# Start-up vector loads moved to the SP queue, the last dense-FFN step peeled and interleaved on PE/ACT/DVE, MoE result split pulled into the unit loop, and separate banks for the two final scatters

A Trainium2 kernel in raw Bass, reviewed for correctness before it was run.

## The reference

~~~python
import math
import jax, jax.numpy as jnp
from jax import lax
import numpy as np
D_MODEL = 1024
BATCH = 1
SEQ = 256
DEPTH = 2
N_SELF = DEPTH // 2
N_CROSS = DEPTH - N_SELF
N_DENSE = (DEPTH + 1) // 2
N_MOE = DEPTH // 2
CONV_WIDTH = 3
N_HEADS = 16
HEAD_DIM = D_MODEL // N_HEADS
BLOCK_Q = 128
D_FF = 2816
D_FF_EXPERT = 2816
N_EXPERTS = 8
TOP_K = 2
RMS_EPS = 1e-6
kernel_name = "yoco_shortconv_stickbreaking_moe"
def rms_norm(x, g):
    xf = x.astype(jnp.float32)
    y = xf * lax.rsqrt(jnp.mean(xf * xf, axis=-1, keepdims=True) + RMS_EPS)
    return (y * g.astype(jnp.float32)).astype(x.dtype)
def swiglu(h, w_gu, w_down):
    gate, up = jnp.split(h @ w_gu, 2, axis=-1)
    return (jax.nn.silu(gate) * up) @ w_down
def short_conv_mixer(h, w_in, conv_w, w_out):
    c_gate, val, b_gate = jnp.split(h @ w_in, 3, axis=-1)
    u = c_gate * val
    conv = lax.conv_general_dilated(
        u, conv_w[:, None, :].astype(u.dtype), window_strides=(1,),
        padding=[(CONV_WIDTH - 1, 0)], dimension_numbers=('NWC', 'WIO', 'NWC'),
        feature_group_count=D_MODEL)
    return (b_gate * conv) @ w_out
def stick_breaking_attention(q, k, v):
    seq = q.shape[1]
    scale = 1.0 / math.sqrt(HEAD_DIM)
    outs = []
    for blk in range(seq // BLOCK_Q):
        t0 = blk * BLOCK_Q
        t1 = t0 + BLOCK_Q
        qb = q[:, t0:t1].astype(jnp.float32)
        kb = k[:, :t1].astype(jnp.float32)
        vb = v[:, :t1]
        z = jnp.einsum('bqhd,bshd->bhqs', qb, kb) * scale
        t_idx = t0 + jnp.arange(BLOCK_Q)[:, None]
        s_idx = jnp.arange(t1)[None, :]
        causal = s_idx < t_idx
        log_1m_beta = jnp.where(causal, jax.nn.log_sigmoid(-z), 0.0)
        suffix = lax.cumsum(log_1m_beta, axis=3, reverse=True) - log_1m_beta
        attn = jnp.where(causal, jnp.exp(jax.nn.log_sigmoid(z) + suffix), 0.0)
        outs.append(jnp.einsum('bhqs,bshd->bqhd', attn.astype(vb.dtype), vb))
    return jnp.concatenate(outs, axis=1)
def moe_swiglu(h, w_router, w_gu, w_down):
    logits = (h @ w_router).astype(jnp.float32)
    top_val, top_idx = lax.top_k(logits, TOP_K)
    top_w = jax.nn.softmax(top_val, axis=-1)
    gates = jnp.sum(jax.nn.one_hot(top_idx, N_EXPERTS, dtype=jnp.float32) * top_w[..., None], axis=1)
    y = jnp.zeros_like(h)
    for e in range(N_EXPERTS):
        y = y + gates[:, e:e + 1].astype(h.dtype) * swiglu(h, w_gu[e], w_down[e])
    return y
def setup_inputs(seed: int = 0) -> dict:
    key = jax.random.key(seed)
    ks = jax.random.split(key, 16)
    f32 = jnp.float32
    d = D_MODEL
    def nrm(k, shape, fan_in):
        return jax.random.normal(k, shape, f32) * (fan_in ** -0.5)
    def gain(k, shape):
        return 1.0 + 0.02 * jax.random.normal(k, shape, f32)
    return {
        "x": jax.random.normal(ks[0], (BATCH, SEQ, d), f32),
        "g_mix": gain(ks[1], (DEPTH, d)),
        "g_ffn": gain(ks[2], (DEPTH, d)),
        "g_final": gain(ks[3], (d,)),
        "a_w_in": nrm(ks[4], (N_SELF, d, 3 * d), d),
        "a_conv_w": nrm(ks[5], (N_SELF, CONV_WIDTH, d), CONV_WIDTH),
        "a_w_out": nrm(ks[6], (N_SELF, d, d), d),
        "g_kv": gain(ks[7], (d,)),
        "w_kv": nrm(ks[8], (d, 2 * d), d),
        "b_w_q": nrm(ks[9], (N_CROSS, d, d), d),
        "b_w_o": nrm(ks[10], (N_CROSS, d, d), d),
        "ffn_w_gu": nrm(ks[11], (N_DENSE, d, 2 * D_FF), d),
        "ffn_w_down": nrm(ks[12], (N_DENSE, D_FF, d), D_FF),
        "moe_w_router": nrm(ks[13], (N_MOE, d, N_EXPERTS), d),
        "moe_w_gu": nrm(ks[14], (N_MOE, N_EXPERTS, d, 2 * D_FF_EXPERT), d),
        "moe_w_down": nrm(ks[15], (N_MOE, N_EXPERTS, D_FF_EXPERT, d), D_FF_EXPERT),
    }
def reference(x, g_mix, g_ffn, g_final, a_w_in, a_conv_w, a_w_out, g_kv, w_kv,
              b_w_q, b_w_o, ffn_w_gu, ffn_w_down, moe_w_router, moe_w_gu, moe_w_down):
    bsz, seq, d = x.shape
    k_shared = None
    v_shared = None
    for i in range(DEPTH):
        if i < N_SELF:
            h = rms_norm(x, g_mix[i])
            x = x + short_conv_mixer(h, a_w_in[i], a_conv_w[i], a_w_out[i])
        else:
            if i == N_SELF:
                kv = rms_norm(x, g_kv) @ w_kv
                k_shared, v_shared = jnp.split(kv, 2, axis=-1)
                k_shared = k_shared.reshape(bsz, seq, N_HEADS, HEAD_DIM)
                v_shared = v_shared.reshape(bsz, seq, N_HEADS, HEAD_DIM)
            j = i - N_SELF
            h = rms_norm(x, g_mix[i])
            q = (h @ b_w_q[j]).reshape(bsz, seq, N_HEADS, HEAD_DIM)
            o = stick_breaking_attention(q, k_shared, v_shared).reshape(bsz, seq, d)
            x = x + o @ b_w_o[j]
        h = rms_norm(x, g_ffn[i])
        if i % 2 == 0:
            x = x + swiglu(h, ffn_w_gu[i // 2], ffn_w_down[i // 2])
        else:
            m = i // 2
            y = moe_swiglu(h.reshape(bsz * seq, d), moe_w_router[m], moe_w_gu[m], moe_w_down[m])
            x = x + y.reshape(bsz, seq, d)
    return rms_norm(x, g_final)
_drawn_inputs = setup_inputs
def setup_inputs(seed=0):
    import zlib
    import numpy as np
    out = dict(_drawn_inputs(seed))
    spreads = {}
    factors = {}
    for name, (base, spread) in spreads.items():
        noise = np.random.default_rng([zlib.crc32(name.encode()), seed]).standard_normal(out[name].shape)
        drawn = base * np.exp(spread * noise) if base else spread * noise
        out[name] = __import__('jax').numpy.asarray(drawn.astype(out[name].dtype))
    for name, factor in factors.items():
        out[name] = (out[name] * factor).astype(out[name].dtype)
    return out
~~~

## The kernel before

This version passed the check below.

Parts that the change does not touch are left out, as marked.

~~~python
from contextlib import ExitStack
import concourse.bass as bass
from concourse import mybir
F32 = mybir.dt.float32
F32R = mybir.dt.float32r
I32 = mybir.dt.int32
ALU = mybir.AluOpType
ACT = mybir.ActivationFunctionType
AX = mybir.AxisListType
P = 128
SEQ = 256
D = 1024
KT = D // P
TT = SEQ // P
F = 2816
FC = 256
STEPS = F // FC
NH = 16
HD = D // NH
NE = 8
EPS = 1e-6
UNIT = 2048
HALF = UNIT // 2
RAW = 11
SPLIT = 6
CONV = 3
MAX_ITEMS = NE + 3
U_WIN = 0
U_WOUT = U_WIN + 12
U_FFN = U_WOUT + 4
U_V = U_FFN + 3 * STEPS
U_K = U_V + 4
U_Q = U_K + 4
U_WO = U_Q + 4
U_MOE = U_WO + 4
ITEM_UNITS = 3 * STEPS
SLOTS_STATIC = {
# ... lines 38 to 45 left out
SLOTS_MOE = (0, 1, 6, 7, 8, 9, 10, 2, 3, 4, 5)
# ... lines 47 to 55 left out
ITEM_ORDER = [("gu", 0, 0), ("gu", 0, 1)]
# ... lines 57 to 59 left out
ACT_FFN = TT * STEPS
TR_NORMS = 4 * 4
HT_NORMS = 5 * 4
FIRST_QUARTERS = (0, 2, 1, 3)
Z_BANK = [4, 6, 2, 4, 6, 2, 4, 6]
SCATTER_STEP = (0, 2)
ONEHOT_T_STEP = 4
ONEHOT_STEP = 5
GATHER_STEP = 7
GATHER_T_STEP = 9
# ... lines 70 to 76 left out
def trunk(nc, x_in, g_mix, g_ffn, g_final, w_in, conv_w, w_out, g_kv, w_kv, w_q, w_o,
          ffn_gu, ffn_down, w_router, moe_gu, moe_down, out):
    with ExitStack() as ctx:
        def sb(name, shape, dt=F32):
            return ctx.enter_context(nc.sbuf_tensor(name, shape, dt))
        def sem(name):
            return ctx.enter_context(nc.semaphore(name))
# ... lines 84 to 143 left out
        ATT = 7 * UNIT
# ... lines 145 to 166 left out
        ps = ctx.enter_context(nc.psum_tensor("ps", [P, 8, 512], F32))
        GAIN = {"mix0": 0, "mix1": 8, "ffn0": 16, "ffn1": 24, "kv": 32}
        TAP = 40
# ... lines 170 to 212 left out
        def _(sp):
            def load(u, src, reg=0, units=0):
                s = slot_of(u)
                prev = u - RAW if u >= U_MOE + RAW or units == ITEM_UNITS else prev_on_slot(u)
                if prev is not None:
                    sp.wait_ge(lo_done, lin(reg, 2 * units, 2 * prev + 2))
                if len(src.shape) == 4:
                    dst = slot(s).rearrange("p (k g n) -> p k g n", g=2, n=FC)
                    for g in range(2):
                        sp.dma_start(dst[:, :, g, :], src[:, :, g, :]).then_inc(raw_in[s], 16)
                else:
                    n = src.shape[1]
                    dst = slot(s).rearrange("p (k n) -> p k n", k=n)
                    for g in range(2):
                        part = slice(g * n // 2, (g + 1) * n // 2)
                        sp.dma_start(dst[:, part, :], src[:, part, :]).then_inc(raw_in[s], 16)
            for t in range(TT):
                sp.dma_start(x[:, t], x_in[0, t * P:(t + 1) * P, :]).then_inc(x_in_s, 16)
            sp.wait_ge(vec_in, 64)
            for c in range(3):
                load(U_WIN + c, cols_src(w_in[0], c * D))
            with sp.Fori(0, 3) as r:
                for c in range(3):
                    load(U_WIN + 3 + c, cols_src(w_in[0], r * 256 + (c * D + 256)), r, 3)
            for k in range(4):
                load(U_WOUT + k, rows_src(w_out[0], k))
            sp.dma_start(rw[:, :, :], w_router[0].rearrange("(k p) e -> p k e", p=P)).then_inc(rw_in, 16)
            load(U_FFN, gu_src(ffn_gu[0], 0, 0))
            load(U_FFN + 1, gu_src(ffn_gu[0], 0, 1))
# ... lines 242 to 255 left out
            for k in range(4):
                load(U_WO + k, rows_src(w_o[0], k))
            def item(gu_w, down_w, i, order=ITEM_ORDER, first=False):
                for n, (kind, j, part) in enumerate(order):
                    if first and n < RAW and slot_of(U_MOE + n) == 6:
                        sp.wait_ge(lo_done, 2 * (U_WO + 3) + 2)
                        sp.dma_start(g_row, g_ffn[1:2, :].to_broadcast([P, D])).then_inc(gr_in, 16)
                        sp.wait_ge(ol_done, 4)
                    if first and slot_of(U_MOE + n) == 5 and n < RAW:
                        sp.wait_ge(gx_done, TT)
                    load(U_MOE + n, gu_src(gu_w, j, part) if kind == "gu" else rows_src(down_w, j),
                         0 if first else i, 0 if first else ITEM_UNITS)
            item(moe_gu[0, 0], moe_down[0, 0], 0, first=True)
            with sp.Fori(1, NE) as i:
                item(moe_gu[0][i], moe_down[0][i], i)
            sp.wait_ge(tbl_done, 1)
            items = sp.value_load(table_i[0:1, 0:1], min_val=NE, max_val=MAX_ITEMS)
            with sp.If(items > NE):
# ... lines 274 to 276 left out
            item(moe_gu[0, 0], moe_down[0, 0], items, order=ITEM_ORDER[:3])
            sp.dma_start(xq[:, 0, :], g_final.rearrange("(a n) -> a n", a=1).to_broadcast([P, D])).then_inc(gf_in, 16)
            for t in range(TT):
                sp.wait_ge(out_done, t + 1)
                sp.dma_start(out[0, t * P:(t + 1) * P, :], x[:, t]).then_inc(out_s, 16)
            sp.wait_ge(out_s, 16 * TT)
        @block.gpsimd
        def _(pool):
# ... lines 285 to 315 left out
        def _(act):
            def split(u, reg=0, units=0, loads=0, halves=(0, 1)):
                s = slot_of(u)
                act.wait_ge(raw_in[s], lin(reg, 32 * loads, landed(u)))
                for h in halves:
                    at = 2 * u + h
                    if at >= SPLIT:
                        act.wait_ge(half_used, lin(reg, 2 * units, at - SPLIT + 1))
                    act.activation(whi[:, ring(at)], slot(s)[:, h * HALF:(h + 1) * HALF],
                                   ACT.Copy).then_inc(hi_done, 1)
            def square(n, t, scratch):
                act.activation(scratch, x[:, t], ACT.Square, accum_out=ssq[:, n, t:t + 1])
# ... lines 328 to 330 left out
            def h_quarter(n, q, reg=0, to=hT_hi):
                act.wait_ge(hm_done, lin(reg, 2, n + 1))
                act.activation(to[:, q // 2, 4 * (q % 2):4 * (q % 2) + 4, :],
                               hTf[:, n % 2, :].rearrange("p (k n) -> p k n", k=4), ACT.Copy).then_inc(hh_done, 1)
            def silu(gate_up_unit, bank, buf, scale, reg=0, units=0):
                act.wait_ge(half_used, lin(reg, 2 * units, 2 * gate_up_unit + 2))
                act.activation(act_sb[:, buf, :], ps[:, bank, 0:FC], ACT.Silu, scale=scale).then_inc(silu_done, 1)
            def act_high(n, bank, buf, reg=0, tiles=0):
                act.wait_ge(at_done, lin(reg, tiles, n + 1))
                act.activation(actT_hi[:, buf, :], ps[:, bank, 0:FC], ACT.Copy).then_inc(ah_done, 1)
            def conv_high(m, reg=0):
                act.wait_ge(conv_done, lin(reg, 1, m + 1))
                act.activation(mix_hi[:, bass.ds(lin(reg, 512, 512 * m), 512)], conv_a.rearrange("p c n -> p (c n)"),
                               ACT.Copy).then_inc(ch_done, 1)
            row = 0
            for src in (g_mix.rearrange("a (k p) -> (a k) p", p=P), g_ffn.rearrange("a (k p) -> (a k) p", p=P),
                        g_kv.rearrange("(k p) -> k p", p=P), conv_w[0].rearrange("a (k p) -> (a k) p", p=P)):
                n = src.shape[0]
                act.dma_start(raw[row:row + n, 8 * UNIT:8 * UNIT + P], src).then_inc(vec_in, 16)
                row += n
            for h in range(2):
                for n in (2 * h, 2 * h + 1):
                    h_quarter(n, FIRST_QUARTERS[n])
                split(U_WIN, halves=(h,))
            act.wait_ge(const_done, 1)
            act.wait_ge(x_in_s, 16 * TT)
            for t in range(TT):
                square(0, t, xq[:, t])
            deviation(0)
# ... lines 360 to 382 left out
            act.wait_ge(rw_in, 16)
            act.activation(rw_hi[:, 0:KT * NE], rw[:, :, :].rearrange("p k e -> p (k e)"), ACT.Copy).then_inc(rh_done, 1)
            act.wait_ge(rstd_done, 2)
            def ffn_step(r, tile_unit):
# ... lines 387 to 391 left out
                for b in range(TT):
                    act_high(b, 6 + b, b, r, TT)
            ffn_step(0, U_FFN + 1)
            with act.Fori(1, STEPS - 1) as r:
                ffn_step(r, U_FFN)
            split(U_V - 1)
            split(U_V)
            for b in range(TT):
                silu(U_V - 3, 4 + b, b, rstd[:, 1, b:b + 1])
            split(U_V + 1)
            for b in range(TT):
                act_high(TT * (STEPS - 1) + b, 6 + b, b)
            act.wait_ge(x_ready, 6)
            square(2, 0, xq[:, 0])
            for q in range(2):
                h_quarter(8 + q, q)
            split(U_V + 2)
            act.wait_ge(x_ready, 8)
            square(2, 1, xq[:, 1])
            for q in range(2, 4):
                h_quarter(8 + q, q)
# ... lines 413 to 420 left out
            act.wait_ge(rstd_done, 3)
            act.wait_ge(half_used, 2 * U_V + 8)
            for q in range(4):
                act.activation(vtok[:, q // 2, 512 * (q % 2):512 * (q % 2) + 512], ps[:, 4 + q, :], ACT.Copy,
# ... lines 425 to 442 left out
            def out_high(k):
                act.wait_ge(o_copied, 2 * k + 2)
                act.activation(mixT_hi[:, 2 * k:2 * k + 2, :], oT[:, 2 * k:2 * k + 2, :], ACT.Copy).then_inc(oh_done, 1)
            for r in range(KT + 1):
                if r < KT:
# ... lines 448 to 467 left out
            for t in range(TT):
                act.wait_ge(gx_done, t + 1)
                act.activation(xs_hi[:, t], xq[:, t], ACT.Copy).then_inc(xs_hi_done, 1)
            act.preload_act_table(ACT.Exp)
            split(U_MOE + 2)
# ... lines 473 to 475 left out
            def slot_rstd():
                act.activation(rstd_slot, ps[:, 5, 0:1], ACT.Copy).then_inc(rslot_done, 1)
            def gathered(item):
                for q in range(2):
                    act.wait_ge(xg_ps, lin(item, 2, q + 1))
                    act.activation(hTf[:, q, :], ps[:, 2 + q, :], ACT.Copy).then_inc(xg_done, 1)
            def item_high(item):
                act.wait_ge(tr_done, lin(item, 2, TR_NORMS + 2))
                act.activation(hflat_hi[:, 0:D].rearrange("p (a n) -> p a n", a=2), ps[:, 2:4, :],
                               ACT.Copy).then_inc(hh_done, 1)
            act.wait_ge(ht_done, HT_NORMS)
            gathered(0)
# ... lines 488 to 490 left out
            slot_rstd()
            act.activation(onehotT[:, 0, :], ident[:, :], ACT.Copy, scale=0.0)
            act.activation(onehotT[:, 1, :], ident[:, :], ACT.Copy, scale=0.0).then_inc(onehT_done, 1)
            act.wait_ge(tbl_done, 1)
            items = act.value_load(table_i[0:1, 0:1], min_val=NE, max_val=MAX_ITEMS)
            with act.Fori(0, items) as i:
                for n in range(3, ITEM_UNITS + 3):
                    kind, j, part = ITEM_ORDER[n - 3]
                    split(U_MOE + n, i, ITEM_UNITS, 3, (0,))
                    if kind == "gu" and part == 1 and j == 0:
                        act.wait_ge(rslot_done, i + 1)
                    if kind == "gu" and part == 1:
                        silu(U_MOE + n - 3, 4 + j % 2, j % 2, rstd_slot, i, ITEM_UNITS)
                    last_gu = kind == "gu" and part == 1 and j == STEPS - 1
                    if last_gu:
                        item_high(i + 1)
                    else:
                        split(U_MOE + n, i, ITEM_UNITS, 3, (1,))
                    done = tile_after(n - 3)
                    if done is not None:
                        act_high(ACT_FFN + done, 6 + done % 2, done % 2, i, STEPS)
                    if kind == "gu" and part == 1 and j == ONEHOT_T_STEP:
                        act.wait_ge(onehT_ps, i + 1)
                        act.activation(onehotT[:, :, :].rearrange("p a b -> p (a b)"), ps[:, 3, 0:2 * P],
                                       ACT.Copy).then_inc(onehT_done, 1)
                    if kind == "down" and j == GATHER_STEP - 1:
                        gathered(i + 1)
                    if last_gu:
                        act.wait_ge(rslot_ps, i + 2)
                        act.wait_ge(act_done, i * STEPS + (ACT_FFN + STEPS))
                        slot_rstd()
                        split(U_MOE + n, i, ITEM_UNITS, 3, (1,))
                act.wait_ge(half_used, i * (2 * ITEM_UNITS) + 2 * (U_MOE + ITEM_UNITS))
                act.activation(two(y_hi), ps[:, 0:2, :], ACT.Copy).then_inc(yh_done, 1)
            act.preload_act_table(ACT.Sqrt)
            for t in range(TT):
                act.wait_ge(comb_done, items * TT + (t + 1))
                square(4, t, hTf[:, :, :].rearrange("p a b -> p (a b)"))
                act.activation(std[:, 4, t:t + 1], ssq[:, 4, t:t + 1], ACT.Sqrt, bias=eps_col,
                               scale=1.0 / D).then_inc(std_done, 1)
        @block.vector
        def _(dve):
            def split(u, reg=0, units=0, halves=(0, 1)):
                s = slot_of(u)
                for h in halves:
                    at = 2 * u + h
                    dve.wait_ge(hi_done, lin(reg, 2 * units, at + 1))
                    dve.tensor_tensor(wlo[:, ring(at)], slot(s)[:, h * HALF:(h + 1) * HALF], whi[:, ring(at)],
                                      ALU.subtract).then_inc(lo_done, 1)
            def inverse(n):
                dve.wait_ge(std_done, n + 1)
# ... lines 542 to 547 left out
            def rows(n):
                dve.wait_ge(rrow_ps, n)
                dve.tensor_copy(rrow[:, :], ps[:, 3, 0:SEQ]).then_inc(rrow_done, 1)
                dve.wait_ge(rrow_done, n)
            def scale_quarter(n, bank, gain, q, reg=0, tr=0):
                dve.wait_ge(tr_done, lin(reg, 2, tr + 1))
                if n >= 2:
# ... lines 555 to 558 left out
            def low_quarter(n, q, reg=0, to=(hT_hi, hT_lo)):
                dve.wait_ge(hh_done, lin(reg, 2, n + 1))
                k = 4 * (q % 2)
                dve.tensor_tensor(to[1][:, q // 2, k:k + 4, :], hTf[:, n % 2, :].rearrange("p (k n) -> p k n", k=4),
                                  to[0][:, q // 2, k:k + 4, :], ALU.subtract).then_inc(ht_done, 1)
            def quarter_pair(n, tr, q0, gain, to=(hT_hi, hT_lo)):
                for q in (q0, q0 + 1):
                    scale_quarter(n + q, q, gain, q, tr=tr + q)
                for q in (q0, q0 + 1):
                    low_quarter(n + q, q, to=to)
            def mult(n, bank, buf, scale, reg=0, tiles=0):
                dve.wait_ge(silu_done, lin(reg, tiles, n + 1))
                dve.scalar_tensor_tensor(act_sb[:, buf, :], ps[:, bank, FC:2 * FC], scale, act_sb[:, buf, :],
                                         ALU.mult, ALU.mult).then_inc(act_done, 1)
            def act_low(n, bank, buf, reg=0, tiles=0):
                dve.wait_ge(ah_done, lin(reg, tiles, n + 1))
                dve.tensor_tensor(actT_lo[:, buf, :], ps[:, bank, 0:FC], actT_hi[:, buf, :],
                                  ALU.subtract).then_inc(al_done, 1)
            def add_result(u, n, t):
                if t == 0:
                    dve.wait_ge(y0_done, n + 1)
                else:
                    dve.wait_ge(half_used, 2 * u + 2)
                for c in range(2):
                    xs = x[:, t, 512 * c:512 * c + 512]
# ... lines 584 to 613 left out
            def conv_low(m, reg=0):
                dve.wait_ge(ch_done, lin(reg, 1, m + 1))
                at = bass.ds(lin(reg, 512, 512 * m), 512)
                dve.tensor_tensor(mix_lo[:, at], conv_a.rearrange("p c n -> p (c n)"), mix_hi[:, at],
                                  ALU.subtract).then_inc(cl_done, 1)
            dve.wait_ge(vecT_ps, 1)
            dve.tensor_copy(vecT[:, :], ps[:, 7, 0:64]).then_inc(vecT_done, 1)
# ... lines 621 to 659 left out
            dve.tensor_tensor(rw_lo[:, 0:KT * NE], rw[:, :, :].rearrange("p k e -> p (k e)"), rw_hi[:, 0:KT * NE],
                              ALU.subtract).then_inc(rl_done, 1)
            def ffn_step(r):
                split(U_FFN + 2, r, 3)
# ... lines 664 to 666 left out
                split(U_FFN + 4, r, 3)
                for b in range(TT):
                    act_low(b, 6 + b, b, r, TT)
            with dve.Fori(0, STEPS - 1) as r:
                ffn_step(r)
            split(U_V - 1)
            split(U_V)
            for b in range(TT):
                mult(TT * (STEPS - 1) + b, 4 + b, b, rstd[:, 1, b:b + 1])
            split(U_V + 1)
            for b in range(TT):
                act_low(TT * (STEPS - 1) + b, 6 + b, b)
            add_result(U_V - 1, 1, 0)
            quarter_pair(8, 8, 0, "kv")
            add_result(U_V - 1, 1, 1)
            split(U_V + 2)
            quarter_pair(8, 8, 2, "kv")
            inverse(2)
            diagonals(2)
            split(U_V + 3)
            quarter_pair(12, 8, 0, "mix1", (hq_hi, hq_lo))
            split(U_K)
            quarter_pair(12, 8, 2, "mix1", (hq_hi, hq_lo))
            def columns(u, n, bank, to, scale):
                dve.wait_ge(half_used, 2 * u + 2)
                dve.scalar_tensor_tensor(to[:, 2 * n:2 * n + 2, :], ps[:, bank, :].rearrange("p (c n) -> p c n", c=2),
                                         scale, rrow[:, :].unsqueeze(1).to_broadcast([P, 2, SEQ]), ALU.mult,
# ... lines 694 to 709 left out
            def split_softplus(c):
# ... lines 711 to 714 left out
                dve.wait_ge(lh_done, c + 1)
                dve.tensor_tensor(l_lo[c % 2], lpart[c % 2], l_hi[c % 2], ALU.subtract).then_inc(ll_done, 1)
            def out_copy(c):
                dve.wait_ge(o_done, c + 1)
                dve.tensor_copy(oT[:, c, :], ps[:, Z_BANK[c], 0:SEQ]).then_inc(o_copied, 1)
            def out_low(k):
                dve.wait_ge(oh_done, k + 1)
                dve.tensor_tensor(mixT_lo[:, 2 * k:2 * k + 2, :], oT[:, 2 * k:2 * k + 2, :],
                                  mixT_hi[:, 2 * k:2 * k + 2, :], ALU.subtract).then_inc(ol_done, 1)
            for r in range(KT + 2):
                if r >= 2:
# ... lines 726 to 750 left out
            dve.wait_ge(xs_hi_done, 1)
            dve.tensor_tensor(xs_lo[:, 0], xq[:, 0], xs_hi[:, 0], ALU.subtract).then_inc(xs_done, 1)
            dve.wait_ge(lT_ps, 1)
            dve.tensor_copy(logitsT, ps[0:NE, 6, 0:SEQ]).then_inc(lT_done, 1)
# ... lines 755 to 773 left out
            dve.wait_ge(xs_hi_done, 2)
            dve.tensor_tensor(xs_lo[:, 1], xq[:, 1], xs_hi[:, 1], ALU.subtract).then_inc(xs_done, 1)
            dve.wait_ge(sel_done, 1)
            dve.wait_ge(pos_ps, 1)
# ... lines 778 to 782 left out
                dve.drain()
                for t in range(TT):
                    dve.tensor_scalar(onehot[:, t], iota[:, :], pos_now[:, t:t + 1], None, ALU.is_equal)
                dve.drain()
                dve.tensor_copy(onehot_r[:, :, :], onehot[:, :, :]).then_inc(oneh_done, 1)
            def item_low(item):
                dve.wait_ge(hh_done, lin(item, 1, HT_NORMS + 1))
                dve.tensor_tensor(hflat_lo[:, 0:D].rearrange("p (a n) -> p a n", a=2), ps[:, 2:4, :],
                                  hflat_hi[:, 0:D].rearrange("p (a n) -> p a n", a=2), ALU.subtract).then_inc(ht_done, 1)
            def combine(r, t):
                if t == 0:
                    dve.tensor_copy(gate_now, item_gate[:, :, bass.ds(r, 1)].rearrange("p t o -> p (t o)"))
                    dve.drain()
                dve.wait_ge(sc_done, r * TT + (t + 1))
                dve.scalar_tensor_tensor(two(x[:, t]), ps[:, 2:4, :], gate_now[:, t:t + 1], two(x[:, t]), ALU.mult,
                                         ALU.add).then_inc(comb_done, 1)
            one_hots(0)
            dve.wait_ge(expo_done, TT)
            dve.tensor_tensor(score, expo, sel, ALU.mult)
            dve.tensor_scalar(over, ps[:, 7, 2 * NE:3 * NE], P + 0.5, None, ALU.is_gt)
            dve.drain()
            dve.tensor_reduce(den, score, AX.X, ALU.add)
            dve.tensor_tensor(pair_gt[:, 0], over.unsqueeze(1).to_broadcast([P, NE, NE]), lower8, ALU.mult)
            dve.drain()
# ... lines 807 to 831 left out
            for y in (y_hi, y_lo):
                last = dve.tensor_scalar(y.rearrange("p (a n) -> p a n", n=P),
                                         ones[:, :].unsqueeze(1).to_broadcast([P, KT, P]), 0.0, None, ALU.mult)
            last.then_inc(yl_done, 1)
            split(U_MOE + 2)
            dve.wait_ge(tbl_done, 1)
            items = dve.value_load(table_i[0:1, 0:1], min_val=NE, max_val=MAX_ITEMS)
            with dve.Fori(0, items) as i:
                for n in range(3, ITEM_UNITS + 3):
                    kind, j, part = ITEM_ORDER[n - 3]
                    split(U_MOE + n, i, ITEM_UNITS, (0,))
                    if kind == "gu" and part == 1:
                        mult(ACT_FFN + j, 4 + j % 2, j % 2, rstd_slot, i, STEPS)
                    last_gu = kind == "gu" and part == 1 and j == STEPS - 1
                    if not last_gu:
                        split(U_MOE + n, i, ITEM_UNITS, (1,))
                    done = tile_after(n - 3)
                    if done is not None:
                        act_low(ACT_FFN + done, 6 + done % 2, done % 2, i, STEPS)
                    if kind == "gu" and part == 0 and j - 1 in SCATTER_STEP:
                        combine(i, SCATTER_STEP.index(j - 1))
                    if kind == "gu" and part == 0 and j == ONEHOT_STEP + 1:
                        dve.wait_ge(onehT_ps, i + 1)
                        one_hots(i + 1)
                    if last_gu:
                        item_low(i + 1)
                        split(U_MOE + n, i, ITEM_UNITS, (1,))
                dve.wait_ge(yh_done, i + 1)
                dve.tensor_tensor(two(y_lo), ps[:, 0:2, :], two(y_hi), ALU.subtract).then_inc(yl_done, 1)
            for t in range(TT):
                combine(items, t)
            dve.wait_ge(gf_in, 16)
            for t in range(TT):
                dve.wait_ge(std_done, 4 + t + 1)
                dve.reciprocal(rstd[:, 4, t:t + 1], std[:, 4, t:t + 1]).then_inc(rstd_done, 1)
                dve.wait_ge(rstd_done, 4 + t + 1)
                dve.scalar_tensor_tensor(x[:, t], x[:, t], rstd[:, 4, t:t + 1], xq[:, 0], ALU.mult,
                                         ALU.mult).then_inc(out_done, 1)
        @block.tensor
        def _(pe):
            def product(to, left, right, first, last):
                pe.matmul(to, left[0], right[0], start=first, stop=False, skip_group_check=True)
                pe.matmul(to, left[0], right[1], start=False, stop=False, skip_group_check=True)
                return pe.matmul(to, left[1], right[0], start=False, stop=last, skip_group_check=True)
            def half(at, reg=0, units=0):
                pe.wait_ge(lo_done, lin(reg, 2 * units, at + 1))
                return ring(at).start
            def weights(start, n):
                return whi[:, start:start + n], wlo[:, start:start + n]
            def to_cols(u, bank, reg=0, units=0, hs=(hT_hi, hT_lo), fresh=False):
                for h in range(2):
                    r0 = half(2 * u + h, reg, units)
                    if fresh:
                        pe.wait_ge(ht_done, 2 + 2 * h)
                    for c in range(2):
                        for k in range(4):
                            kt = 4 * h + k
                            last = product(ps[:, bank, c * SEQ:(c + 1) * SEQ].rearrange("p (t n) -> p t n", t=TT),
                                           weights(r0 + 256 * k + P * c, P),
                                           (hs[0][:, :, kt, :], hs[1][:, :, kt, :]),
                                           first=(h == 0 and c == 0 and k == 0), last=(kt == KT - 1))
                    last.then_inc(half_used, 1)
            def k_rows(u, kt0, left, tokens, banks, ends, reg=0, units=0, halves=(0, 1)):
                for h in halves:
                    r0 = half(2 * u + h, reg, units)
                    for t in range(tokens):
                        last = rows_product(r0, left(kt0 + h, t), banks[2 * t:2 * t + 2],
                                            ends[0] and h == 0, ends[1] and h == 1)
                    last.then_inc(half_used, 1)
            def rows_product(r0, left, banks, first, last):
                for c in range(2):
                    mm = product(ps[:, banks[c], :], left, weights(r0 + 512 * c, 512), first, last)
                return mm
            def k_rows_last(units, left, before_last):
                halves = [(2 * u + h, kt0 + h, first and h == 0) for u, kt0, first in units for h in range(2)]
                for t in range(TT):
                    for n, (at, kt, first) in enumerate(halves):
# ... lines 909 to 912 left out
                        if t == 1:
                            last.then_inc(half_used, 1)
                        elif end:
                            last.then_inc(y0_done, 1)
            def gate_up(ua, tokens, banks, reg=0, units=0, parts=(0, 1)):
                for part in parts:
                    for h in range(2):
                        r0 = half(2 * (ua + part) + h, reg, units)
                        for t in range(tokens):
                            for k in range(2):
                                kt = 4 * part + 2 * h + k
                                last = product(ps[:, banks[t], :], (hT_hi[:, t, kt, :], hT_lo[:, t, kt, :]),
                                               weights(r0 + 512 * k, 512), first=(kt == 0), last=(kt == KT - 1))
                        last.then_inc(half_used, 1)
            def mix_left(kt, t):
                return mixT_hi[:, kt, t * P:(t + 1) * P], mixT_lo[:, kt, t * P:(t + 1) * P]
# ... lines 929 to 939 left out
            def spread_rstd(n):
# ... lines 941 to 943 left out
                last.then_inc(rrow_ps, 1)
            def act_transposes(n, bank, buf, reg=0, tiles=0):
                pe.wait_ge(act_done, lin(reg, tiles, n + 1))
                for s in range(2):
                    last = pe.transpose(ps[:, bank, s * P:(s + 1) * P], act_sb[:, buf, s * P:(s + 1) * P], ident[:, :])
                last.then_inc(at_done, 1)
            pe.wait_ge(ident_done, 1)
            pe.wait_ge(vec_in, 64)
            pe.transpose(ps[:, 7, 0:64], vrows, ident[0:64, 0:64]).then_inc(vecT_ps, 1)
            pe.wait_ge(x_in_s, 16 * TT)
# ... lines 954 to 965 left out
                to_cols(U_WIN + 2, 6, r, 3)
            win_step(0, True)
            with pe.Fori(1, 4) as r:
                win_step(r, False)
            for k in range(2):
                pe.wait_ge(cl_done, k + 1)
                k_rows(U_WOUT + k, 2 * k, mix_left, TT, range(4), (k == 0, False))
            pe.wait_ge(cl_done, 4)
            k_rows_last([(U_WOUT + 2, 4, False), (U_WOUT + 3, 6, False)], mix_left, lambda: transposes(1, 0))
            def down(u, r, ends, n, units=0):
                pe.wait_ge(al_done, lin(r, TT, n + TT))
                k_rows(u, 0, lambda h, t: (actT_hi[:, t, P * h:P * (h + 1)], actT_lo[:, t, P * h:P * (h + 1)]),
                       TT, range(4), ends, r, units)
            def ffn_step(r, ends):
                pe.wait_ge(act_done, lin(r, TT, TT))
                gate_up(U_FFN + 2, TT, (4, 5), r, 3)
                down(U_FFN + 4, r, ends, 0, 3)
                for b in range(TT):
                    act_transposes(TT + b, 6 + b, b, r, TT)
            for t in range(TT):
                for part in range(2):
                    for h in range(2):
# ... lines 988 to 996 left out
                            last = product(ps[:, 4 + t, :], h_left(kt, t), weights(r0 + 512 * k, 512),
                                           first=(kt == 0), last=(kt == KT - 1))
                        if t == 1:
                            last.then_inc(half_used, 1)
                        elif part == 0 and h == 1:
                            transposes(1, 1)
            for b in range(TT):
                act_transposes(b, 6 + b, b)
            ffn_step(0, (True, False))
            with pe.Fori(1, STEPS - 1) as r:
                ffn_step(r, (False, False))
            pe.wait_ge(al_done, TT * STEPS)
            k_rows_last([(U_V - 1, 0, False)],
                        lambda h, t: (actT_hi[:, t, P * h:P * (h + 1)], actT_lo[:, t, P * h:P * (h + 1)]),
                        lambda: transposes(2, 0))
            for t in range(TT):
                for u in range(3):
                    for h in range(2):
                        if (u, h) in ((0, 0), (2, 0)):
                            pe.wait_ge(ht_done, 8 + 2 * t + 1 + u // 2)
                        last = rows_product(half(2 * (U_V + u) + h), h_left(2 * u + h, t), (4 + 2 * t, 5 + 2 * t),
                                            u + h == 0, False)
                        if t == 1:
                            last.then_inc(half_used, 1)
                    if (t, u) == (0, 0):
                        transposes(2, 1)
# ... lines 1023 to 1116 left out
            pe.matmul(ps[:, 7, 2 * NE:3 * NE], ones[:, :], sel[:, 0], start=True, stop=False)
            pe.matmul(ps[:, 7, 2 * NE:3 * NE], ones[:, :], sel[:, 1], start=False, stop=True).then_inc(pos_ps, 1)
            def gather(item):
                pe.wait_ge(oneh_done, item + 1)
# ... lines 1121 to 1131 left out
                    pe.wait_ge(xg_done, item * 2 + (q + 1))
                    for k in range(4):
                        last = pe.transpose(ps[:, 2 + q, k * P:(k + 1) * P], hTf[:, q, k * P:(k + 1) * P], ident[:, :])
                    last.then_inc(tr_done, 1)
            def expert_down(j, i, halves=(0, 1)):
                pe.wait_ge(al_done, i * STEPS + (ACT_FFN + j + 1))
                k_rows(U_MOE + ITEM_ORDER.index(("down", j, 0)), 0,
                       lambda h, t: (actT_hi[:, j % 2, P * h:P * (h + 1)], actT_lo[:, j % 2, P * h:P * (h + 1)]),
                       1, (0, 1), (j == 0, j == STEPS - 1), i, ITEM_UNITS, halves)
            def scatter(r, t):
                if t == 0:
                    pe.wait_ge(yl_done, r + 1)
                    pe.wait_ge(onehT_done, r + 1)
                else:
                    pe.wait_ge(comb_done, r * TT + 1)
                for c in range(2):
                    cols = slice(512 * c, 512 * c + 512)
                    pe.matmul(ps[:, 2 + c, :], onehotT[:, t, :], y_hi[:, cols], start=True, stop=False)
                    last = pe.matmul(ps[:, 2 + c, :], onehotT[:, t, :], y_lo[:, cols], start=False, stop=True)
                last.then_inc(sc_done, 1)
            pe.wait_ge(xs_done, TT)
            gather(0)
            gather_rstd()
            gather_transposes(0)
            pe.wait_ge(tbl_done, 1)
            items = pe.value_load(table_i[0:1, 0:1], min_val=NE, max_val=MAX_ITEMS)
            with pe.Fori(0, items) as i:
                pe.wait_ge(ht_done, i + (HT_NORMS + 1))
                for j in range(STEPS):
                    n = 0 if j == 0 else 3 * j - 1
                    pe.wait_ge(act_done, i * STEPS + (ACT_FFN + max(j - 1, 0)))
                    gate_up(U_MOE + n, 1, (4 + j % 2,), i, ITEM_UNITS, (0,))
                    if j == 1:
# ... lines 1165 to 1178 left out
                    if j == STEPS - 1:
                        pe.wait_ge(act_done, i * STEPS + (ACT_FFN + j))
                        gather_rstd()
                        expert_down(j - 1, i, (0,))
                        act_transposes(ACT_FFN + j, 6 + j % 2, j % 2, i, STEPS)
                        expert_down(j - 1, i, (1,))
                    elif j > 0:
                        expert_down(j - 1, i)
                    if 0 < j < STEPS - 1:
                        act_transposes(ACT_FFN + j, 6 + j % 2, j % 2, i, STEPS)
                expert_down(STEPS - 1, i)
            for t in range(TT):
                scatter(items, t)
_INS = ["x", "g_mix", "g_ffn", "g_final", "a_w_in", "a_conv_w", "a_w_out", "g_kv", "w_kv", "b_w_q", "b_w_o",
        "ffn_w_gu", "ffn_w_down", "moe_w_router", "moe_w_gu", "moe_w_down"]
def kernel(**inputs):
    import numpy as np
    import concourse.bacc as bacc
    from concourse.bass_utils import run_bass_kernel_spmd
    nc = bacc.Bacc("TRN2", target_bir_lowering=False, num_devices=1)
    arrays, args = {}, []
    for name in _INS:
        a = np.ascontiguousarray(inputs[name])
        arrays[f"in_{name}"] = a
        args.append(nc.dram_tensor(f"in_{name}", a.shape, mybir.dt.from_np(a.dtype), kind="ExternalInput").ap())
    args.append(nc.dram_tensor("out_y", (1, SEQ, D), F32, kind="ExternalOutput").ap())
# ... lines 1205 to 1208 left out
~~~

## The change

The change removes waits at four seams of the kernel. The small gain and conv vectors are issued first on SP, so SP can start the weight loads without waiting for them. The last looped FFN step is unrolled token by token, so token 0's hi/lo split can overlap token 1's down product. In the MoE loop the item result is split into `y_hi`/`y_lo` before the second half of the last weight split, and the final two scatters use banks 2–3 and 0–1 so the second need not wait for the first combine.

~~~diff
--- before.py
+++ after.py
@@ -225,11 +225,16 @@
                     dst = slot(s).rearrange("p (k n) -> p k n", k=n)
                     for g in range(2):
                         part = slice(g * n // 2, (g + 1) * n // 2)
                         sp.dma_start(dst[:, part, :], src[:, part, :]).then_inc(raw_in[s], 16)
+            row = 0
+            for src in (g_mix.rearrange("a (k p) -> (a k) p", p=P), g_ffn.rearrange("a (k p) -> (a k) p", p=P),
+                        g_kv.rearrange("(k p) -> k p", p=P), conv_w[0].rearrange("a (k p) -> (a k) p", p=P)):
+                n = src.shape[0]
+                sp.dma_start(raw[row:row + n, 8 * UNIT:8 * UNIT + P], src).then_inc(vec_in, 16)
+                row += n
             for t in range(TT):
                 sp.dma_start(x[:, t], x_in[0, t * P:(t + 1) * P, :]).then_inc(x_in_s, 16)
-            sp.wait_ge(vec_in, 64)
             for c in range(3):
                 load(U_WIN + c, cols_src(w_in[0], c * D))
             with sp.Fori(0, 3) as r:
                 for c in range(3):
@@ -341,14 +346,8 @@
             def conv_high(m, reg=0):
                 act.wait_ge(conv_done, lin(reg, 1, m + 1))
                 act.activation(mix_hi[:, bass.ds(lin(reg, 512, 512 * m), 512)], conv_a.rearrange("p c n -> p (c n)"),
                                ACT.Copy).then_inc(ch_done, 1)
-            row = 0
-            for src in (g_mix.rearrange("a (k p) -> (a k) p", p=P), g_ffn.rearrange("a (k p) -> (a k) p", p=P),
-                        g_kv.rearrange("(k p) -> k p", p=P), conv_w[0].rearrange("a (k p) -> (a k) p", p=P)):
-                n = src.shape[0]
-                act.dma_start(raw[row:row + n, 8 * UNIT:8 * UNIT + P], src).then_inc(vec_in, 16)
-                row += n
             for h in range(2):
                 for n in (2 * h, 2 * h + 1):
                     h_quarter(n, FIRST_QUARTERS[n])
                 split(U_WIN, halves=(h,))
@@ -397,11 +396,11 @@
             split(U_V - 1)
             split(U_V)
             for b in range(TT):
                 silu(U_V - 3, 4 + b, b, rstd[:, 1, b:b + 1])
+            act_high(TT * (STEPS - 1), 6, 0)
             split(U_V + 1)
-            for b in range(TT):
-                act_high(TT * (STEPS - 1) + b, 6 + b, b)
+            act_high(TT * (STEPS - 1) + 1, 7, 1)
             act.wait_ge(x_ready, 6)
             square(2, 0, xq[:, 0])
             for q in range(2):
                 h_quarter(8 + q, q)
@@ -496,8 +495,11 @@
             with act.Fori(0, items) as i:
                 for n in range(3, ITEM_UNITS + 3):
                     kind, j, part = ITEM_ORDER[n - 3]
                     split(U_MOE + n, i, ITEM_UNITS, 3, (0,))
+                    if n == ITEM_UNITS + 2:
+                        act.wait_ge(half_used, i * (2 * ITEM_UNITS) + 2 * (U_MOE + ITEM_UNITS))
+                        act.activation(two(y_hi), ps[:, 0:2, :], ACT.Copy).then_inc(yh_done, 1)
                     if kind == "gu" and part == 1 and j == 0:
                         act.wait_ge(rslot_done, i + 1)
                     if kind == "gu" and part == 1:
                         silu(U_MOE + n - 3, 4 + j % 2, j % 2, rstd_slot, i, ITEM_UNITS)
@@ -519,10 +521,8 @@
                         act.wait_ge(rslot_ps, i + 2)
                         act.wait_ge(act_done, i * STEPS + (ACT_FFN + STEPS))
                         slot_rstd()
                         split(U_MOE + n, i, ITEM_UNITS, 3, (1,))
-                act.wait_ge(half_used, i * (2 * ITEM_UNITS) + 2 * (U_MOE + ITEM_UNITS))
-                act.activation(two(y_hi), ps[:, 0:2, :], ACT.Copy).then_inc(yh_done, 1)
             act.preload_act_table(ACT.Sqrt)
             for t in range(TT):
                 act.wait_ge(comb_done, items * TT + (t + 1))
                 square(4, t, hTf[:, :, :].rearrange("p a b -> p (a b)"))
@@ -672,11 +672,11 @@
             split(U_V - 1)
             split(U_V)
             for b in range(TT):
                 mult(TT * (STEPS - 1) + b, 4 + b, b, rstd[:, 1, b:b + 1])
+            act_low(TT * (STEPS - 1), 6, 0)
             split(U_V + 1)
-            for b in range(TT):
-                act_low(TT * (STEPS - 1) + b, 6 + b, b)
+            act_low(TT * (STEPS - 1) + 1, 7, 1)
             add_result(U_V - 1, 1, 0)
             quarter_pair(8, 8, 0, "kv")
             add_result(U_V - 1, 1, 1)
             split(U_V + 2)
@@ -788,14 +788,14 @@
             def item_low(item):
                 dve.wait_ge(hh_done, lin(item, 1, HT_NORMS + 1))
                 dve.tensor_tensor(hflat_lo[:, 0:D].rearrange("p (a n) -> p a n", a=2), ps[:, 2:4, :],
                                   hflat_hi[:, 0:D].rearrange("p (a n) -> p a n", a=2), ALU.subtract).then_inc(ht_done, 1)
-            def combine(r, t):
+            def combine(r, t, bank=2):
                 if t == 0:
                     dve.tensor_copy(gate_now, item_gate[:, :, bass.ds(r, 1)].rearrange("p t o -> p (t o)"))
                     dve.drain()
                 dve.wait_ge(sc_done, r * TT + (t + 1))
-                dve.scalar_tensor_tensor(two(x[:, t]), ps[:, 2:4, :], gate_now[:, t:t + 1], two(x[:, t]), ALU.mult,
+                dve.scalar_tensor_tensor(two(x[:, t]), ps[:, bank:bank + 2, :], gate_now[:, t:t + 1], two(x[:, t]), ALU.mult,
                                          ALU.add).then_inc(comb_done, 1)
             one_hots(0)
             dve.wait_ge(expo_done, TT)
             dve.tensor_tensor(score, expo, sel, ALU.mult)
@@ -839,8 +839,11 @@
             with dve.Fori(0, items) as i:
                 for n in range(3, ITEM_UNITS + 3):
                     kind, j, part = ITEM_ORDER[n - 3]
                     split(U_MOE + n, i, ITEM_UNITS, (0,))
+                    if n == ITEM_UNITS + 2:
+                        dve.wait_ge(yh_done, i + 1)
+                        dve.tensor_tensor(two(y_lo), ps[:, 0:2, :], two(y_hi), ALU.subtract).then_inc(yl_done, 1)
                     if kind == "gu" and part == 1:
                         mult(ACT_FFN + j, 4 + j % 2, j % 2, rstd_slot, i, STEPS)
                     last_gu = kind == "gu" and part == 1 and j == STEPS - 1
                     if not last_gu:
@@ -855,12 +858,10 @@
                         one_hots(i + 1)
                     if last_gu:
                         item_low(i + 1)
                         split(U_MOE + n, i, ITEM_UNITS, (1,))
-                dve.wait_ge(yh_done, i + 1)
-                dve.tensor_tensor(two(y_lo), ps[:, 0:2, :], two(y_hi), ALU.subtract).then_inc(yl_done, 1)
-            for t in range(TT):
-                combine(items, t)
+            for t in range(TT):
+                combine(items, t, 2 - 2 * t)
             dve.wait_ge(gf_in, 16)
             for t in range(TT):
                 dve.wait_ge(std_done, 4 + t + 1)
                 dve.reciprocal(rstd[:, 4, t:t + 1], std[:, 4, t:t + 1]).then_inc(rstd_done, 1)
@@ -971,12 +972,13 @@
                 pe.wait_ge(cl_done, k + 1)
                 k_rows(U_WOUT + k, 2 * k, mix_left, TT, range(4), (k == 0, False))
             pe.wait_ge(cl_done, 4)
             k_rows_last([(U_WOUT + 2, 4, False), (U_WOUT + 3, 6, False)], mix_left, lambda: transposes(1, 0))
+            def act_left(h, t):
+                return actT_hi[:, t, P * h:P * (h + 1)], actT_lo[:, t, P * h:P * (h + 1)]
             def down(u, r, ends, n, units=0):
                 pe.wait_ge(al_done, lin(r, TT, n + TT))
-                k_rows(u, 0, lambda h, t: (actT_hi[:, t, P * h:P * (h + 1)], actT_lo[:, t, P * h:P * (h + 1)]),
-                       TT, range(4), ends, r, units)
+                k_rows(u, 0, act_left, TT, range(4), ends, r, units)
             def ffn_step(r, ends):
                 pe.wait_ge(act_done, lin(r, TT, TT))
                 gate_up(U_FFN + 2, TT, (4, 5), r, 3)
                 down(U_FFN + 4, r, ends, 0, 3)
@@ -1002,14 +1004,23 @@
                             transposes(1, 1)
             for b in range(TT):
                 act_transposes(b, 6 + b, b)
             ffn_step(0, (True, False))
-            with pe.Fori(1, STEPS - 1) as r:
+            with pe.Fori(1, STEPS - 2) as r:
                 ffn_step(r, (False, False))
-            pe.wait_ge(al_done, TT * STEPS)
-            k_rows_last([(U_V - 1, 0, False)],
-                        lambda h, t: (actT_hi[:, t, P * h:P * (h + 1)], actT_lo[:, t, P * h:P * (h + 1)]),
-                        lambda: transposes(2, 0))
+            pe.wait_ge(act_done, TT * (STEPS - 1))
+            gate_up(U_V - 4, TT, (4, 5))
+            pe.wait_ge(al_done, TT * (STEPS - 1))
+            for t in range(TT):
+                for h in range(2):
+                    last = rows_product(half(2 * (U_V - 2) + h), act_left(h, t), (2 * t, 2 * t + 1), False, False)
+                    if t == 1:
+                        last.then_inc(half_used, 1)
+                act_transposes(TT * (STEPS - 1) + t, 6 + t, t)
+            def last_act_left(h, t):
+                pe.wait_ge(al_done, TT * (STEPS - 1) + t + 1)
+                return act_left(h, t)
+            k_rows_last([(U_V - 1, 0, False)], last_act_left, lambda: transposes(2, 0))
             for t in range(TT):
                 for u in range(3):
                     for h in range(2):
                         if (u, h) in ((0, 0), (2, 0)):
@@ -1137,18 +1148,18 @@
                 pe.wait_ge(al_done, i * STEPS + (ACT_FFN + j + 1))
                 k_rows(U_MOE + ITEM_ORDER.index(("down", j, 0)), 0,
                        lambda h, t: (actT_hi[:, j % 2, P * h:P * (h + 1)], actT_lo[:, j % 2, P * h:P * (h + 1)]),
                        1, (0, 1), (j == 0, j == STEPS - 1), i, ITEM_UNITS, halves)
-            def scatter(r, t):
+            def scatter(r, t, bank=2):
                 if t == 0:
                     pe.wait_ge(yl_done, r + 1)
                     pe.wait_ge(onehT_done, r + 1)
-                else:
+                elif bank == 2:
                     pe.wait_ge(comb_done, r * TT + 1)
                 for c in range(2):
                     cols = slice(512 * c, 512 * c + 512)
-                    pe.matmul(ps[:, 2 + c, :], onehotT[:, t, :], y_hi[:, cols], start=True, stop=False)
-                    last = pe.matmul(ps[:, 2 + c, :], onehotT[:, t, :], y_lo[:, cols], start=False, stop=True)
+                    pe.matmul(ps[:, bank + c, :], onehotT[:, t, :], y_hi[:, cols], start=True, stop=False)
+                    last = pe.matmul(ps[:, bank + c, :], onehotT[:, t, :], y_lo[:, cols], start=False, stop=True)
                 last.then_inc(sc_done, 1)
             pe.wait_ge(xs_done, TT)
             gather(0)
             gather_rstd()
@@ -1187,9 +1198,9 @@
                     if 0 < j < STEPS - 1:
                         act_transposes(ACT_FFN + j, 6 + j % 2, j % 2, i, STEPS)
                 expert_down(STEPS - 1, i)
             for t in range(TT):
-                scatter(items, t)
+                scatter(items, t, 2 - 2 * t)
 _INS = ["x", "g_mix", "g_ffn", "g_final", "a_w_in", "a_conv_w", "a_w_out", "g_kv", "w_kv", "b_w_q", "b_w_o",
         "ffn_w_gu", "ffn_w_down", "moe_w_router", "moe_w_gu", "moe_w_down"]
 def kernel(**inputs):
     import numpy as np
~~~

## The check

The check is the build for the chip, then a run in the instruction-level simulator with its race detector on. The run must end, and the outputs must be finite and agree with the reference within bounds. The ways it can end:

A. it passes
B. a data race: two accesses to the same memory (SBUF, PSUM or DRAM) that nothing orders, a PSUM bank conflict among them
C. a semaphore race: a wait that different increments can meet, or an increment or clear that is not ordered with a wait and can change what the wait sees
D. deadlock or hang: instructions wait on each other for ever, whether the build finds the cycle, the simulator stops, or the run times out
E. NaN or inf turns up in an output or on the way
F. wrong values: finite, but they differ from the reference by more than the check allows
G. a read of memory that was never written or still holds another tile's data, or an access out of bounds
H. the build refuses the kernel: no space, an operand or instruction that the hardware rules do not allow, or a check of the builder such as low-precision accumulation
I. the chip stops the program with an error

## The review, before the run

**Vector loads without `sp.wait_ge(vec_in, 64)`.** The four DMAs write rows 0–63 (16+16+8+24) of raw slot 8. PE still has `pe.wait_ge(vec_in, 64)` before transposing `vrows`. Any later load into slot 8 already had to follow that PE read in the passing version, and the read follows the landing. The chain is visible: DVE opens with `dve.wait_ge(vecT_ps, 1)`, its splits raise `lo_done`, and SP waits on `lo_done` when it reuses slots. The slot table is hidden. However, a slot 8 load issued before any such wait would have raced with the transpose before the change too.

**FFN peel, numbers.** STEPS=11, TT=2. The loop now runs r=1..8 after r=0, and the peeled code is r=9.
- Units U_FFN+29, +30 and +31 are U_V-4, U_V-3 and U_V-2. The ring offsets agree modulo 3 units.
- `act_done` is awaited at 20 = 2·9+2, and `al_done` at 20. Both equal the old `lin` values.
- `half_used` rises in half order: four in `gate_up`, then U_V-2's two halves at t=1, after t=0 has read both.
- The start flags are False, as in the loop.

**FFN buffers.**
- `act_transposes(20, 6, 0)` overwrites bank 6, whose last reader, `act_low(18)`, is covered by `al_done` ≥ 20. Bank 7 is covered the same way.
- `act_high(20)` writes `actT_hi[:, 0]` after `at_done` ≥ 21. PE raises that after its t=0 products have read buffer 0. Token 1 reads buffer 1, and `act_high(21)` waits for 22.
- `last_act_left` waits `al_done` 21 or 22, so each token reads its own finished tile.
- Banks 4–5 are reused by V after PE waited `act_done` ≥ 22. Banks 6–7 are reused after `al_done` ≥ 22.

**FFN deadlock hunt.** This place deserves the least trust.
- ACT's `split(U_V-1)` and `split(U_V)` need `half_used` up to 2·U_V-4, which the peeled `gate_up` provides before any down product.
- The silus and mults then give `act_done` 21 and 22, so PE passes the transposes at t=0.
- ACT's `act_high(20)` follows. `split(U_V+1)` needs 2·U_V-2, raised at t=1, and PE needs nothing from that split to get there.
- PE later waits `al_done` 22. That needs `split(U_V+1)` on ACT and DVE, and `at_done` 22, both reachable by then.
- Keeping the old order of `act_high`/`split(U_V+1)` would not have been circular either.

**MoE result split.** At n=35 the unit is ("down", 10).
- The new `half_used` target is 2·(U_MOE+33) plus 66 per trip. The second-half split of unit U_MOE+35 waits on the same number, so no new dependency appears.
- PE needs `expert_down(10)`: its weights were split at n=32. Tile 10's `act_high`/`act_low` must precede n=35, because the first-half split there already requires half 0 of that unit consumed.
- DVE waits `yh_done` ≥ i+1 after its own half 0, and ACT raises it without needing DVE's half 1. Counts stay one per trip.
- Banks 0–1 are not rewritten until the next item's `expert_down(0)`, after the scatter that waits on `yl_done`. The old `y_hi`/`y_lo` were read by earlier scatters, ahead of those `half_used` increments in PE order.

**Final scatters.**
- t=0 uses banks 2–3 and t=1 uses banks 0–1.
- The dropped `comb_done` wait only protected banks 2–3.
- Banks 0–1 were last read by `y_hi` (ACT) and `y_lo` (DVE). `pe.wait_ge(yl_done, r + 1)` in the t=0 scatter covers both. The expert accumulation closed with stop on both banks, and the scatter restarts with `start=True`.
- `combine(items, t, 2 - 2 * t)` reads the matching banks after `sc_done` items·2+t+1. DVE reads banks 2–3 while PE writes banks 0–1, so there is no bank conflict.
- In-loop calls keep bank 2 and the wait.

**Other.** Shapes, dtypes, accumulation order within each output bank and uninitialised reads are unchanged. `act_left` and `last_act_left` are defined before use.

Chances: A 93%, B 2.5%, C 0.5%, D 2%, E 0.3%, F 0.8%, G 0.3%, H 0.5%, I 0.1%.

Forecast: A

## The result

The version passed the check.

## Which parts matter

Each of these was run through the same check:

- the change without its part at lines 229 to 350 (from `for t in range(TT):`) of the kernel before: passed the check
- the change without its part at lines 1145 to 1191 (from `else:`) of the kernel before: gave wrong values ("output 0 (1, 256, 1024): relative error 8.513e-02 (under 2e-2 is asked for); farthest at (0, 175, 959): -1.2708804607391357 for 0.221420556306839")

## Why

The version passed. The deciding order at each risky place is as follows.

**Final scatters and combines.** `scatter(items, t, 2 - 2 * t)` puts tile 0 in banks 2–3 and tile 1 in banks 0–1. `combine(items, t, 2 - 2 * t)` reads the same pair after `dve.wait_ge(sc_done, r * TT + (t + 1))`. Tile 1 may skip `comb_done` because it no longer overwrites the banks that combine 0 reads. Banks 0–1 still hold the last item's result until ACT and DVE have copied it. `pe.wait_ge(yl_done, r + 1)`, in the scatter of tile 0 just before, covers both: the `y_lo` subtract waits for `yh_done` first. The first matmul on each bank uses `start=True`.

One run decides how tightly the two sides are tied. With the part at lines 1145 to 1191 left out, PE goes back to banks 2–3 for both tiles, while DVE still reads banks 0–1 for tile 1. Banks 0–1 then hold the last item's slot rows, not scattered to tokens, so finite wrong values are added. The report names token 175, which lies in tile 1. The kept `comb_done` wait and `sc_done` order the accesses, so no race shows; only the values are wrong.

**Peeled FFN step.** The loop now ends at r=8 and the peeled code is r=9. PE waits for `TT * (STEPS - 1)` = 20 on `act_done` and `al_done`, the loop's own 2·9+2.
- PE raises `at_done` 21 only after token 0's down product, so `act_high` of tile 20 cannot overwrite `actT_hi[:, 0]` early.
- Token 1 still needs unit U_V-2 in the ring. Its `half_used` rises only under `if t == 1:`, and `split(U_V+1)` waits for those counts, 2·U_V-3 and 2·U_V-2. Raising at token 0 would have freed the halves too early (not run).
- `last_act_left` waits for 21 at token 0 and 22 at token 1. Without the `+ t`, this wait would no longer keep token 1 from reading buffer 1 before `act_low` wrote it (not run).

In code order, PE's wait for `act_done` 21 stands before its token-1 products. ACT's silus and DVE's mults stand before `split(U_V + 1)` and need no `half_used` count beyond those of the peeled `gate_up`, so there is no circle there.

**MoE result copy.** At n=35 the new wait is for 2·U_MOE+66 plus 66 per trip. The split of that unit's second half waits for the same number, at − 5 with at = 2·(U_MOE+35)+1. Half 0 already needs 2·U_MOE+65, that is, half of the last down product. So tile 10's `act_low` must already precede this point. `yh_done` and `yl_done` still rise once per trip.

**Vector loads.** The same four DMAs raise `vec_in` to 64, and PE still waits for 64 before it reads `vrows`. With the part at lines 229 to 350 left out the rest also passed, so the other edits do not need the move; the move alone was not run.

**Not settled.** The FFN peel and the MoE move were not left out on their own. The slot table, `tile_after`, part of `k_rows_last` and PE's in-loop scatter calls are in lines left out, so those links rest on the pass and on the unchanged waits around them.

## On a chip

The DMA page of the Trainium skill says a DMA semaphore shows all data landed only at its full count; PE's wait for 64 over four DMAs of 16 meets that. The skill's PSUM page measured accesses by two engines to different banks as clean, which the final overlap of PE on banks 0–1 with DVE on banks 2–3 needs. No run on a chip is shown, so neither behaviour there nor any gain in time is established.

## The review in hindsight

The forecast was right. The step that decided it at the scatters was the pairing of three facts: the dropped `comb_done` wait "only protected banks 2–3", `yl_done` covers the readers of banks 0–1, and `combine` reads the matching banks. The run without the PE side of that pairing gave wrong values in a tile-1 token, which confirms that the match carries the result.

The FFN trace also holds: the counts 20, 21 and 22 and the `half_used` rise at token 1 come out as stated. For the MoE copy the review compared the new wait with one already in the same unit, which closed the deadlock question without the hidden `tile_after`.

The review called the FFN peel the least trustworthy place; no run shown tests that part alone. The bank pairing, which it checked on both sides, is where a one-sided edit is shown to break the kernel.

## What to carry to other kernels

When a buffer choice becomes a parameter on the producer, check that the consumer takes the same value for every call; a mismatch can be fully ordered and give only wrong numbers, as the run without the PE side did. When a wait is dropped because the data moved to another bank, name the last readers and writers of the new bank and what orders the new write after each of them. The Trainium skill's PSUM page advises guarding PSUM by bank and quadrant, so make that check per bank.
